# A change to a kernel

A Trainium2 kernel in raw Bass. Each change is traced through the code before it is run; then its result is given, and at the end why.

## The inputs

From the reference program:

~~~python
D_MODEL = 1024
BATCH = 1
SEQ = 2048
DEPTH = 1
DEC_BATCH = 8
DEC_SEQ = 4
PAST_LEN = 4096
PAGE_SIZE = 128
HEAD_DIM = 64
D_ATT = D_MODEL // 2
N_HEADS = D_ATT // HEAD_DIM
N_KV_HEADS = 2
IDX_HEADS = 4
IDX_DIM = 64
TOPK_MAX = 256
Q_BLOCK = 128
N_BUCKETS = 32
MAX_DISTANCE = 128
D_SSD = D_MODEL - D_ATT
SSD_HEAD_DIM = 64
SSD_HEADS = D_SSD // SSD_HEAD_DIM
SSD_GROUPS = 2
D_STATE = 64
CONV_W = 4
CONV_DIM = D_SSD + 2 * SSD_GROUPS * D_STATE
SSD_CHUNK = 128
N_EXPERT_GROUPS = 4
EXPERTS_PER_GROUP = 8
N_EXPERTS = N_EXPERT_GROUPS * EXPERTS_PER_GROUP
TOP_K_INNER = 2
D_EXPERT = D_MODEL // 2
ROW_BLOCK = 128
EPS = 1e-6
SPLIT_SIZES = (D_ATT, N_KV_HEADS * HEAD_DIM, N_KV_HEADS * HEAD_DIM, IDX_HEADS * IDX_DIM, IDX_DIM, IDX_HEADS, D_SSD, CONV_DIM, SSD_HEADS)
IN_DIM = D_ATT + 4 * N_KV_HEADS * HEAD_DIM // 2 + IDX_HEADS * IDX_DIM + IDX_DIM + IDX_HEADS + D_SSD + CONV_DIM + SSD_HEADS
kernel_name = 'hymba_dsa_ssd_hier_moe_step'
~~~

The reference program's inputs, by name, type and shape:

~~~text
x_prompt: float32 [1, 2048, 1024]
x_sample: float32 [8, 4, 1024]
cache_k: float32 [1, 320, 128, 2, 64]
cache_v: float32 [1, 320, 128, 2, 64]
cache_kidx: float32 [1, 320, 128, 64]
state_conv: float32 [1, 8, 3, 768]
state_ssm: float32 [1, 8, 8, 64, 64]
page_table: int32 [8, 32]
rel_bias: float32 [32, 8]
norm1_w: float32 [1, 1024]
w_in: float32 [1, 1024, 2380]
conv_w: float32 [1, 4, 768]
conv_b: float32 [1, 768]
dt_bias: float32 [1, 8]
a_log: float32 [1, 8]
d_skip: float32 [1, 8]
ssd_norm_w: float32 [1, 512]
w_out: float32 [1, 1024, 1024]
norm2_w: float32 [1, 1024]
w_router_group: float32 [1, 1024, 4]
b_router_group: float32 [1, 4]
w_router_expert: float32 [1, 1024, 32]
b_router_expert: float32 [1, 32]
w_gate: float32 [1, 32, 1024, 512]
w_up: float32 [1, 32, 1024, 512]
w_down: float32 [1, 32, 512, 1024]
norm_f_w: float32 [1024]
~~~

## The kernel

This version passes the check below. Parts that the changes do not touch are left out, as marked.

~~~python
from contextlib import ExitStack
import numpy as np
import concourse.bass as bass
from concourse import mybir
F32 = mybir.dt.float32
I32 = mybir.dt.int32
U32 = mybir.dt.uint32
BF16 = mybir.dt.bfloat16
ALU = mybir.AluOpType
ACT = mybir.ActivationFunctionType
AX = mybir.AxisListType
ds = bass.ds
P = 128
D = 1024
KD = D // P
SEQ = 2048
DEC_B, DEC_T = 8, 4
DEC = DEC_B * DEC_T
TOK = SEQ + DEC
TILES = SEQ // P
PAST = 4096
PAGE = 128
NPAGE = PAST // PAGE
KEYS_DEC = PAST + DEC_T
HD = 64
HEADS, KVH, IDXH = 8, 2, 4
TOPK = 256
SSD_H, SSD_G, STATE = 8, 2, 64
CONV_DIM = 768
CT = CONV_DIM // P
XBC0, Z0, DT0 = 1604, 1092, 2372
IN_DIM = 2380
WV0, WI0, WD0, WQI0, WKI0, WZ0, WX0 = 640, 768, 772, 780, 1036, 1100, 1612
NEXP = 32
NGRP = 4
DE = 512
EPS = 1e-6
NEG = -1.0e30
LOW = -1.0e37
LEAD = 64
BR = 32
SHIFT = BR.bit_length() - 1
UPE = LEAD // BR
UNITS = NEXP * UPE
LEAST = 2
UNSURE = (UNITS + LEAST * NEXP) * BR
MAXS = LEAST * NEXP + 2 * -(-(TOK - LEAD - LEAST * BR) // BR)
GROUP = 4
GW = GROUP * P
NG = TILES // GROUP
# ... lines 51 to 56 stand in the diff
MASKN = GW * (NG - 1)
MASKW = sum(GW * (NG - 2) + P * (s + 1) for s in range(GROUP))
def rel_bucket(dist):
    n = np.maximum(dist, 0)
    part = (np.log(np.maximum(n, 1).astype(np.float32) / np.float32(16)) / np.float32(np.log(8.0)) * np.float32(16))
    return np.where(n < 16, n, np.minimum(16 + part.astype(np.int32), 31))
def constants():
    c = {}
    r = np.arange(P)
    c["ident"] = np.eye(P)
    c["upto"] = r[:, None] <= r[None, :]
    c["before"] = r[:, None] < r[None, :]
    c["neg_after"] = np.where(r[:, None] <= r[None, :], 0.0, NEG)
    d = np.arange(DEC)
    same = d[:, None] // DEC_T == d[None, :] // DEC_T
    pad = np.zeros((P, 4 * DEC))
    pad[:DEC, 0:DEC] = same & (d[:, None] <= d[None, :])
    pad[:DEC, DEC:2 * DEC] = same
    pad[:DEC, 2 * DEC:3 * DEC] = np.where(same & (d[:, None] <= d[None, :]), 0.0, NEG)
    pad[:DEC, 3 * DEC:3 * DEC + DEC_B] = d[:, None] // DEC_T == np.arange(DEC_B)[None, :]
    c["dec"] = pad
    c["qpos"] = r[:, None] + P * np.arange(TILES)[None, :]
    rel = np.zeros((P, 384))
    dist = 255 - np.arange(383)
    rel[rel_bucket(dist), np.arange(383)] = 1.0
    rel[BUCKETS:] = 0
    c["bucket_prompt"] = rel
    near = np.zeros((P, NEAR))
    mt = np.zeros((P, DEC_T))
    for t in range(DEC_T):
        key = KEYS_DEC - NEAR + np.arange(NEAR)
        near[t * BUCKETS + rel_bucket(PAST + t - key), np.arange(NEAR)] = 1.0
        mt[t * BUCKETS:(t + 1) * BUCKETS, t] = 1.0
    c["bucket_dec"] = near
    c["t_of_row"] = mt
    c["t_mod"] = r[:, None] % DEC_T == np.arange(DEC_T)[None, :]
    c["dec_adm"] = np.where(np.arange(DEC_T)[None, :] > r[:, None], LOW, 0.0)
    c["dec_adm_t"] = np.where(r[:, None] > np.arange(DEC_T)[None, :], LOW, 0.0)
    c["same_row"] = r[:, None] % DEC == r[None, :] % DEC
    c["seg_before"] = c["same_row"] & (r[:, None] // DEC < r[None, :] // DEC)
    c["p_mod"] = np.stack([r, r % 32, r // 32, r // 64], 1)
    c["iota_e"] = np.broadcast_to(np.arange(NEXP), (P, NEXP))
    c["grp_of_e"] = np.broadcast_to(np.arange(NEXP) // 8, (P, NEXP))
    c["bit_f"] = np.broadcast_to(np.append(2.0 ** np.arange(BITS - 1, -1, -1), 0), (P, BITS + 1))
    tok = r[:, None] + P * np.arange(TILES + 1)[None, :]
    c["tok"] = tok
    cols, at = {}, 0
    arrays = []
    for k, v in c.items():
        v = np.asarray(v, np.float32)
        cols[k] = (at, at + v.shape[1])
        at += v.shape[1]
        arrays.append(v)
    return np.ascontiguousarray(np.concatenate(arrays, 1)), cols
CONST, CCOL = constants()
ROWK = 8
PER = P * ROWK // PAGE
MG = NPAGE // PER
PSEG = PAST // MG
SEG = PSEG + DEC_T
def picks():
    r, c = np.arange(P), np.arange(P)
    p = {}
    shift = np.zeros((P, P + DEC - DEC_T))
    for m in range(MG):
        for h in range(IDXH):
            for t in range(DEC_T):
                shift[32 * m + DEC_T * h + t, DEC - DEC_T + 32 * m + t] = 1.0
    p["shift"] = shift
    p["page"] = r[:, None] // (PAGE // ROWK) == np.arange(PER)[None, :]
    p["row"] = r[:, None] % (PAGE // ROWK)
    p["adm"] = np.where(r[:, None] < 3 * DEC, -3.0e38, np.where(np.arange(DEC_T)[None, :] > r[:, None] % DEC_T, LOW, 0.0))
    p["row_of"] = (r[:, None] // 32 == c[None, :] // 32) & (r[:, None] % DEC_T == c[None, :] % DEC_T)
    p["seq"] = r[:, None] % 32 // DEC_T == np.arange(DEC_B)[None, :]
    cols, at = {}, 0
    for k, v in p.items():
        cols[k] = (at, at + v.shape[1])
        at += v.shape[1]
    return np.ascontiguousarray(np.concatenate([np.asarray(v, np.float32) for v in p.values()], 1)), cols
PICK, PK = picks()
# ... lines 137 to 140 left out
class Alloc:
# ... lines 142 to 154 left out
    def sem(self, name):
        sem = self.nc.alloc_semaphore(name=f"{self.stage}_{name}")
        self.sems.append(sem)
        return sem
# ... lines 159 to 162 left out
def load_gate_up(sp, io, buf, e, sem):
    for n, name in enumerate(("w_gate", "w_up")):
        sp.dma_start(buf[:, :, n, :], io[name][0, e].rearrange("(k p) f -> p k f", p=P)).then_inc(sem, 16)
def load_down(sp, io, buf, e, sem):
    sp.dma_start(buf[:], io["w_down"][0, e].rearrange("(k p) f -> p k f", p=P)).then_inc(sem, 16)
# ... lines 168 to 174 left out
def project(nc, io, keep):
    with Alloc(nc, "pj") as a:
# ... lines 177 to 192 left out
        half = a.sb("half", [P, GROUP])
# ... lines 194 to 332 left out
        def _(pool):
            pool.memset(half[:], -0.5)
            pool.memset(halo[:], 0.0).then_inc(powd, 1)
            pool.wait_ge(powd, 1)
            def normalise(g, parts, subs):
                pool.wait_ge(mean, g + 1)
                pool.tensor_tensor(rstd[0:parts, :], ms[0:parts, :], half[0:parts, :], ALU.pow).then_inc(powd, 1)
# ... lines 340 to 370 left out
        def _(v):
# ... lines 372 to 415 left out
            def index_scores(h, s):
                row = row_of(h, s)
                for kc in range(h + 1):
                    wd = width(h, s, kc)
                    dst = row[:, GW * kc:GW * kc + wd]
                    v.drain()
                    if kc == h:
                        if s:
                            v.memset(dst[:, 0:P * s], 0.0)
                        v.tensor_scalar(dst[:, P * s:wd], keep["before"], LOW, None, ALU.mult)
                    for hd in range(IDXH):
# ... lines 427 to 429 left out
                        if kc < h and hd == 0:
                            v.tensor_scalar(dst, rl[:, hd, 0:wd], weight, None, ALU.mult).then_inc(sc_ok, 1)
                        else:
                            v.scalar_tensor_tensor(dst, rl[:, hd, 0:wd], weight, dst, ALU.mult, ALU.add).then_inc(sc_ok, 1)
# ... lines 434 to 569 left out
        def _(act_e):
# ... lines 571 to 601 left out
            def silu(g, m):
                act_e.wait_ge(conved_p if m % 2 else conved_v, CT // 2 * g + m // 2 + 1)
                buf = act[:, m % 2, :]
                act_e.activation(buf, buf, ACT.Silu).then_inc(silud, 1)
# ... lines 606 to 668 left out
        def _(pe):
# ... lines 670 to 696 left out
            def index_products(h, s, kc):
                wd = width(h, s, kc)
                b = blocks_before(h, s, kc)
                for h0 in (0, 2):
                    if b:
                        pe.wait_ge(relu_ok, IDXH * (b - 1) + h0 + 2)
                    for hd in (h0, h0 + 1):
                        hs = slice(HD * (hd % 2), HD * (hd % 2) + HD)
                        bank = (rw if hd < 2 else zp)[hd % 2]
                        pe.matmul(bank[:, 0:wd], qis[hs, hd // 2, P * s:P * s + P], keep["kiT"][hs, GW * kc:GW * kc + wd],
# ... lines 707 to 784 left out
def ssd_prompt(nc, io, keep):
    with Alloc(nc, "sp") as a:
# ... lines 787 to 789 left out
        after = a.sb("after", [P, P])
        ident_b, mask_b = a.sb("ident_b", [P, P], BF16), a.sb("mask_b", [P, P], BF16)
        half = a.sb("half", [P, 2])
# ... lines 793 to 834 left out
        def _(sp):
# ... lines 836 to 850 left out
            for c in range(NC):
                if 2 <= c < 2 + DEC_B:
                    b = c - 2
                    for half in range(2):
                        sp.dma_start(keep["raw"][:, b, half, :].rearrange("q (g n) -> q g n", g=2),
                                     io["state_ssm"][0, b].rearrange("(g c h) p n -> c (h p) g n", g=2, c=2)[half]).then_inc(keep["raw_in"], 16)
# ... lines 857 to 874 left out
        def _(pool):
            pool.memset(half[:], -0.5)
            pool.wait_ge(prep_v, 4)
            def power(c):
                pool.wait_ge(ms_ok, c + 1)
                pool.tensor_tensor(rstd[:], ms[:], half[:], ALU.pow).then_inc(pow_ok, 1)
# ... lines 881 to 900 left out
        def _(s):
# ... lines 902 to 918 left out
            def decays(c, half):
                s.wait_ge(seg_ok, c + 2)
                s.wait_ge(yd_ok, max(c, 1) if isinstance(c, int) else c)
                for n in range(2):
                    s.activation(dec[:, half, 4 * n:4 * n + 4, :], seg[n][:].rearrange("p (h i) -> p h i", i=P), ACT.Exp).then_inc(dec_ok, 1)
# ... lines 924 to 1130 left out
def ssd_sample(nc, io, keep):
    with Alloc(nc, "sd") as a:
# ... lines 1133 to 1180 left out
        def _(pool):
# ... lines 1182 to 1186 left out
            pool.tensor_tensor(rstd[:], ms[:], keep["half"][0:R, 0:2], ALU.pow).then_inc(pow_ok, 1)
# ... lines 1188 to 1343 left out
def score_sample(nc, io, keep):
    with Alloc(nc, "ss") as a:
# ... lines 1346 to 1413 left out
        def _(v):
# ... lines 1415 to 1422 left out
            for half in range(2):
                for h in range(IDXH):
                    hs = slice(HD * (h % 2), HD * (h % 2) + HD)
                    v.tensor_copy(qib[HD * half:HD * half + HD, :, T * h:T * h + T], keep["qiTd"][hs, h // 2, :].rearrange("p (b t) -> p b t", t=T))
# ... lines 1427 to 1587 left out
def attend_prompt(nc, io, keep):
    with Alloc(nc, "ap") as a:
# ... lines 1590 to 1655 left out
        def use_half(n, half):
            j, c = order[n]
            return piece0[j] + len(pieces(TILE[j])) * c + 2 * n + half
        def before(use):
            for n in range(FIRST):
                for half in range(2):
                    if use_half(n, half) == use:
                        return relu_ok, IDXH * n + 2 * half + 2
# ... lines 1664 to 1824 left out
                    v.tensor_scalar(dst[:, P * s:w], keep["before"], LOW, None, ALU.mult)
# ... lines 1826 to 1985 left out
        def _(pe):
# ... lines 1987 to 1990 left out
            def index_half(n, half):
                s, kc, w = index_block(n)
                use = use_half(n, half)
                if kc == 0 and half == 0:
                    pe.wait_ge(qi_in[s], 16)
                free(use)
                for h in (2 * half, 2 * half + 1):
# ... lines 1998 to 2326 left out
def mix_out(nc, io, keep):
    with Alloc(nc, "mo") as a:
# ... lines 2329 to 2398 left out
        def _(sp):
# ... lines 2400 to 2427 left out
            for t in range(NT):
# ... lines 2429 to 2444 left out
                if t == 3:
                    load_gate_up(sp, io, keep["ew_gu"], 0, keep["ew_gu_in"])
                if t == 6:
                    load_down(sp, io, keep["ew_d"], 0, keep["ew_d_in"])
        @block.gpsimd
        def _(pool):
            with pool.Fori(0, TILES) as t:
                pool.wait_ge(sm["ms_ok"], t + 1)
                pool.tensor_tensor(rstd[:], ms[:], keep["half"][:, 0:1], ALU.pow).then_inc(sm["pow_ok"], 1)
            pool.wait_ge(sm["ms_ok"], NT)
            pool.tensor_tensor(rstd[0:DEC, :], ms[0:DEC, :], keep["half"][0:DEC, 0:1], ALU.pow).then_inc(sm["pow_ok"], 1)
# ... lines 2456 to 2640 left out
            pe.wait_ge(keep["wo_in"], 16 * (KD + 4))
            pe.wait_ge(sm["xn_ok"], 1)
            pe.sem_inc(sm["near_ok"], 2)
            def unit_map(u, par):
                q = slice(0, rows_of(u))
                pe.wait_ge(sm["one_ok"], u + 2)
                pe.sem_inc(sm["go"], 1)
                for k in range(2):
                    mm = pe.matmul(pm[0:BR, 0:UNITS], oneof[q, par, k, :], oneunit[q, par, k].rearrange("p e u -> p (e u)"),
                                   start=isinstance(u, int) and u == 0 and k == 0, stop=isinstance(u, int) and u == TILES and k == 1)
                mm.then_inc(sm["near_ok"], 1)
            def logits(u):
                q = slice(0, rows_of(u))
                pe.wait_ge(sm["xt_ok"], u + 1)
                pe.sem_inc(sm["go"], 1)
                for k in range(KD):
                    mm = pe.matmul(pl[q, 0:LG], xnT[:, k, q], wr[:, k, :], start=(k == 0), stop=(k == KD - 1))
                mm.then_inc(sm["l_ok"], 1)
            def step(t, par, project, route, late):
                if isinstance(t, int) and t == 1:
                    pe.wait_ge(sm["w_in"], 16 * 4)
                if project:
                    rows = rows_of(t)
                    r = slice(0, rows)
                    if rows == DEC:
                        pe.wait_ge(sm["cd_in"], 16)
                        for k in range(4):
                            mm = pe.transpose(tp[:, k * P:k * P + DEC], catd[:, k * P:(k + 1) * P], ident[r, r])
                        mm.then_inc(sm["cd_t"], 1)
                        pe.wait_ge(sm["cd_ok"], 1)
                    else:
                        pe.wait_ge(c_in[par], 8 * (t - par) + 16)
                    if not (isinstance(t, int) and t < 2):
                        pe.wait_ge(sm["h_ok"], t - 1)
                    for n in range(2):
                        if n and route:
                            logits(t - 2)
                        for k in range(KD):
                            if n == 0 and k == 4:
                                pe.wait_ge(sm["ct_ok"], t + 1)
                                pe.sem_inc(sm["go"], 1)
                            att = catT[:, par, k - 4, r] if k >= 4 else catdT[:, k, :] if rows == DEC else catA[:, par, k, :]
                            mm = pe.matmul(po[par][n][r, :], att, wo[:, k, 512 * n:512 * n + 512], start=(k == 0), stop=(k == KD - 1))
                    mm.then_inc(sm["o_ok"], 1)
                elif route:
                    logits(t - 2)
                if route:
                    q = slice(0, rows_of(t - 2))
                    pe.wait_ge(sm["a_ok"], t - 1)
                    pe.sem_inc(sm["go"], 1)
                    pe.matmul(pr[q, 0:NEXP], keep["before"][q, q], A[q, :], start=True, stop=False)
                    pe.matmul(pr[q, 0:NEXP], ones[:, q], Asum[:], start=False, stop=True).then_inc(sm["r_ok"], 1)
                if late:
                    unit_map(t - 3, 1 - par)
            over_steps(pe, step)
            pe.wait_ge(sm["r_cp"], NT)
            pe.matmul(pr[:, 64:64 + NEXP], ones[:], Asum[:], start=True, stop=True).then_inc(sm["tot_ok"], 1)
            unit_map(TILES, TILES % 2)
            for i in range(2 * NT):
                r = slice(0, rows_of(i // 2))
                pe.wait_ge(sm["oh_ok"], i + 1)
                mm = pe.matmul(pl[0:BR, 0:MAXS], onerow[r, i // 2, i % 2, :], oneblk[r, i, :], start=(i == 0), stop=(i == 2 * NT - 1))
            mm.then_inc(sm["map_ok"], 1)
def h_ring(keep, n):
    return (keep["kT"], keep["kiT"])[n // 2][:, D * (n % 2):D * (n % 2) + D]
def final_norm(keep):
    return keep["V"][:].rearrange("p t d -> p (t d)")[:, 0:D]
def experts(nc, io, keep):
    with Alloc(nc, "ex") as a:
        wgu = [keep["ew_gu"], a.sb("wgu", [P, KD, 2, DE]), keep["wo"][:].rearrange("p k (n f) -> p k n f", n=2)]
        wd = [keep["ew_d"], a.sb("wd", [P, DE // P, D])]
        rows = keep["rows"]
        cur = [a.sb(f"cur{n}", [P, 1], I32) for n in range(2)]
        xgF, xg1, xgS = a.sb("xgF", [P, UPE, D // 4]), a.sb("xg1", [P, D // 4]), a.sb("xgS", [P, D // 4])
        xTF, xTS = a.sb("xTF", [P, KD, UPE, BR]), a.sb("xTS", [P, KD, BR])
        sgF, hidF = a.sb("sgF", [P, DE // 2]), a.sb("hidF", [P, DE // 2])
        sgS, hidS = a.sb("sgS", [P, DE // 4]), a.sb("hidS", [P, DE // 4])
        hTF, hTS = a.sb("hTF", [P, 2, 2, LEAD]), a.sb("hTS", [P, 4, BR])
        yF, yS = a.sb("yF", [P, D // 2]), a.sb("yS", [P, D // 4])
        pguF, phF, pyF, pguS, phS, pyS = (a.ps(n) for n in ("pguF", "phF", "pyF", "pguS", "phS", "pyS"))
# ... lines 2721 to 2730 stand in the diff
            hi = eng.value_load(keep["blocks"][0:1, e + 1:e + 2], min_val=LEAST * (e + 1), max_val=MAXS - LEAST * (NEXP - e - 1))
            return eng.Fori(lo + 1, hi)
# ... lines 2733 to 2745 stand in the diff
            for e in range(2, NEXP):
                if e + 1 < NEXP:
                    gate_up(e + 1)
                down(e)
            for t in range(4):
                sp.dma_start(h_ring(keep, t)[:], io["h"][t * P:t * P + P, :]).then_inc(keep["h_in"][t], 16)
            sp.dma_start(final_norm(keep), io["norm_f_w"].unsqueeze(0).to_broadcast([P, D])).then_inc(keep["nf_in"], 16)
        @block.gpsimd
        def _(pool):
            def gather_first(e):
                for u in range(UPE):
                    pool.indirect_dma_start(xgF[:, u, :], None, quarters, bass.IndirectOffsetOnAxis(ap=rows[:, UPE * e + u:UPE * e + u + 1], axis=0)).then_inc(sm["xgF_in"], 16)
            gather_first(0)
            for e in range(NEXP):
                lo = first_small(pool, e)
                if e:
                    pool.wait_ge(sm["xF_ok"], e + 1)
                pool.tensor_copy(cur[0][:], rows[:, ds(lo + UNITS, 1)])
                pool.drain()
                pool.indirect_dma_start(xg1[:], None, quarters, bass.IndirectOffsetOnAxis(ap=cur[0][:, 0:1], axis=0)).then_inc(sm["xgS_in"], 16)
                if e + 1 < NEXP:
                    if e == 0:
                        pool.wait_ge(sm["xF_ok"], 1)
                    gather_first(e + 1)
                with more_small(pool, e, lo) as b:
                    pool.wait_ge(sm["xS_ok"], b)
                    pool.tensor_copy(cur[1][:], rows[:, ds(b + UNITS, 1)])
                    pool.drain()
                    pool.indirect_dma_start(xgS[:], None, quarters, bass.IndirectOffsetOnAxis(ap=cur[1][:, 0:1], axis=0)).then_inc(sm["xgS_in"], 16)
        @block.scalar
        def _(s):
            s.sem_inc(sm["yS_st"], 16)
            s.sem_inc(sm["yS_cp"], 1)
            def gate_small(b):
                s.wait_ge(sm["guS_ok"], 4 * b + 4)
                s.activation(sgS[:], pguS[:, 0:DE // 4], ACT.Silu).then_inc(sm["sgS_ok"], 1)
            def turned_small(b):
                s.wait_ge(sm["hS_t"], b + 1)
                s.activation(hTS[:], phS[:, 0:P].rearrange("p (k t) -> p k t", k=4), ACT.Copy).then_inc(sm["hS_ok"], 1)
            def copy_small(before):
                s.wait_ge(sm["yS_ok"], 4 * before)
                s.wait_ge(sm["yS_st"], 16 * before)
                s.activation(yS[:], pyS[:, 0:D // 4], ACT.Copy).then_inc(sm["yS_cp"], 1)
            def store_small(before):
                row = s.snap(before * BR + (UNITS - 1) * BR)
                s.wait_ge(sm["yS_cp"], before + 1)
                s.dma_start(io["yslot"][ds(row, BR), :].rearrange("r (q c) -> q r c", q=4), yS[:]).then_inc(sm["yS_st"], 16)
            for e in range(NEXP):
                lo = first_small(s, e)
                s.wait_ge(sm["guF_ok"], 2 * e + 2)
                s.activation(sgF[:], pguF[:, 0:DE // 2], ACT.Silu).then_inc(sm["sgF_ok"], 1)
                if e:
                    copy_small(lo)
                s.wait_ge(sm["hF_t"], e + 1)
                s.activation(hTF[:], phF[:, 0:2 * P].rearrange("p (k h t) -> p k h t", k=2, h=2), ACT.Copy).then_inc(sm["hF_ok"], 1)
                if e:
                    store_small(lo)
                gate_small(lo)
                s.wait_ge(sm["yF_ok"], 2 * e + 2)
                if e:
                    s.wait_ge(sm["yF_st"], 16 * e)
                s.activation(yF[:], pyF[:], ACT.Copy).then_inc(sm["yF_cp"], 1)
                turned_small(lo)
                s.wait_ge(sm["yF_cp"], e + 1)
                s.dma_start(io["yslot"][LEAD * e:LEAD * e + LEAD, :].rearrange("r (t c) -> t r c", t=2), yF[:]).then_inc(sm["yF_st"], 16)
                with more_small(s, e, lo) as b:
                    gate_small(b)
                    copy_small(b)
                    turned_small(b)
                    store_small(b)
            n = first_small(s, NEXP)
            copy_small(n)
            store_small(n)
            s.wait_ge(sm["yF_st"], 16 * NEXP)
            s.wait_ge(sm["yS_st"], n * 16 + 16)
            s.sem_inc(sm["go"], 1)
        @block.vector
        def _(v):
            def turn_first(e):
                v.wait_ge(sm["xgF_in"], 16 * UPE * (e + 1))
                v.transpose(xTF[:].rearrange("p k h t -> p h k t"), xgF[:].rearrange("p h (k t) -> p h k t", t=32)).then_inc(sm["xF_ok"], 1)
            def hidden_small(b):
                v.wait_ge(sm["sgS_ok"], b + 1)
                v.tensor_tensor(hidS[:], sgS[:], pguS[:, DE // 4:DE // 2], ALU.mult).then_inc(sm["hidS_ok"], 1)
            turn_first(0)
            for e in range(NEXP):
                lo = first_small(v, e)
                v.wait_ge(sm["xgS_in"], 16 * lo + 16)
                v.transpose(xTS[:], xg1[:].rearrange("p (k t) -> p k t", t=32)).then_inc(sm["xS_ok"], 1)
                v.wait_ge(sm["sgF_ok"], e + 1)
                v.tensor_tensor(hidF[:], sgF[:], pguF[:, DE // 2:DE], ALU.mult).then_inc(sm["hidF_ok"], 1)
                if e + 1 < NEXP:
                    turn_first(e + 1)
                hidden_small(lo)
                with more_small(v, e, lo) as b:
                    v.wait_ge(sm["xgS_in"], 16 * b + 16)
                    v.transpose(xTS[:], xgS[:].rearrange("p (k t) -> p k t", t=32)).then_inc(sm["xS_ok"], 1)
                    hidden_small(b)
        @block.tensor
# ... lines 2845 to 2851 stand in the diff
                        mm = pe.matmul(pguF[LEAD * t:LEAD * t + LEAD, :], xTF[:, k, :, :], wgu[e % 3][:, k, :, 256 * t:256 * t + 256], start=(k == 0), stop=(k == KD - 1))
                        if k == KD - 1:
                            mm.then_inc(sm["guF_ok"], 1)
                        elif k == 0 and t == 0:
                            mm.then_inc(sm["began"], 1)
            def turn(e):
                pe.wait_ge(sm["hidF_ok"], e + 1)
                for k in range(2):
# ... lines 2860 to 2866 stand in the diff
                for k in range(4):
                    for t in range(2):
                        mm = pe.matmul(pyF[LEAD * t:LEAD * t + LEAD, :], hTF[:, k % 2, k // 2, :], wd[e % 2][:, k, 512 * t:512 * t + 512], start=(k == 0), stop=(k == 3))
                        if k == 3:
                            mm.then_inc(sm["yF_ok"], 1)
            def gate_up_small(e):
                for k in range(KD):
                    for q in range(4):
                        mm = pe.matmul(pguS[BR * q:BR * q + BR, 0:DE // 2], xTS[:, k, :], wgu[e % 3][:, k, :, P * q:P * q + P], start=(k == 0), stop=(k == KD - 1))
                        if k == KD - 1:
                            mm.then_inc(sm["guS_ok"], 1)
            def turn_small(b):
                pe.wait_ge(sm["hidS_ok"], b + 1)
                pe.transpose(phS[:, 0:P], hidS[:], ident).then_inc(sm["hS_t"], 1)
            def down_small(before, e):
                pe.wait_ge(sm["hS_ok"], before)
                pe.wait_ge(sm["yS_cp"], before)
                for k in range(4):
                    for q in range(4):
                        mm = pe.matmul(pyS[BR * q:BR * q + BR, 0:D // 4], hTS[:, k, :], wd[e % 2][:, k, 256 * q:256 * q + 256], start=(k == 0), stop=(k == 3))
                        if k == 3:
                            mm.then_inc(sm["yS_ok"], 1)
            for e in range(NEXP):
                lo = first_small(pe, e)
                gate_up(e)
                if e:
                    down_small(lo, e - 1)
                turn(e)
                pe.wait_ge(sm["xS_ok"], lo + 1)
                gate_up_small(e)
                down(e)
                turn_small(lo)
                with more_small(pe, e, lo) as b:
                    pe.wait_ge(sm["xS_ok"], b + 1)
                    gate_up_small(e)
                    down_small(b, e)
                    turn_small(b)
            n = first_small(pe, NEXP)
            down_small(n, NEXP - 1)
def combine(nc, io, keep):
    with Alloc(nc, "co") as a:
        NT, NB = TILES + 1, 4
        ya, yb, o = (a.sb(n, [P, NB, D]) for n in ("ya", "yb", "o"))
        junk = a.sb("junk", [P, D])
        nf = final_norm(keep)
        ssq, ms, rstd = (a.sb(n, [P, NB]) for n in ("ssq", "ms", "rstd"))
        mixed, sq_ok, ms_ok, pow_ok, o_ok = (a.sem(n) for n in ("mixed", "sq_ok", "ms_ok", "pow_ok", "o_ok"))
        h_in = keep["h_in"]
        y_in, st = ([a.sem(f"{n}{i}") for i in range(NB)] for n in ("y_in", "st"))
        block = a.block()
        def rows_of(t):
            return P if t < TILES else DEC
        @block.sync
        def _(sp):
            def load(t):
                rows = rows_of(t)
                sp.dma_start(h_ring(keep, t % NB)[0:rows, :], io["h"][t * P:t * P + rows, :]).then_inc(h_in[t % NB], 16)
            for t in range(NB, NT):
                sp.wait_ge(o_ok, t - NB + 1)
                load(t)
        @block.gpsimd
        def _(pool):
            def gather(t):
                rows = rows_of(t)
                for k, dst in enumerate((ya, yb)):
                    pool.indirect_dma_start(dst[0:rows, t % NB, :], None, io["yslot"],
                                            bass.IndirectOffsetOnAxis(ap=keep["slot"][0:rows, 2 * t + k:2 * t + k + 1], axis=0)).then_inc(y_in[t % NB], 16)
            for t in range(NB):
                gather(t)
            for t in range(NT):
                r, n = slice(0, rows_of(t)), t % NB
                pool.wait_ge(ms_ok, t + 1)
                if t >= NB:
                    pool.wait_ge(o_ok, t - NB + 1)
                pool.tensor_tensor(rstd[r, n:n + 1], ms[r, n:n + 1], keep["half"][r, 0:1], ALU.pow).then_inc(pow_ok, 1)
                if t + NB < NT:
                    gather(t + NB)
        @block.scalar
        def _(s):
            def store(t):
# ... lines 2947 to 2997 left out
INPUTS = ["x_prompt", "x_sample", "cache_k", "cache_v", "cache_kidx", "state_conv", "state_ssm", "page_table", "rel_bias",
          "norm1_w", "w_in", "conv_w", "conv_b", "dt_bias", "a_log", "d_skip", "ssd_norm_w", "w_out", "norm2_w",
          "w_router_group", "b_router_group", "w_router_expert", "b_router_expert", "w_gate", "w_up", "w_down", "norm_f_w"]
# ... lines 3001 to 3010 left out
def trunk_step(nc, io, stages=99):
# ... lines 3012 to 3014 left out
    with Alloc(nc, "keep") as a:
        keep = {
# ... lines 3017 to 3022 left out
            "half": a.sb("half", [P, 32]),
# ... lines 3024 to 3037 left out
        with Alloc(nc, "ini") as b:
# ... lines 3039 to 3044 left out
            def _(v):
                v.memset(keep["dtr"][:], 0.0)
                v.memset(keep["half"][:], -0.5)
# ... lines 3048 to 3066 left out
        with Alloc(nc, "out") as c:
# ... lines 3068 to 3070 left out
            with Alloc(nc, "pre") as b:
                keep["rows"] = b.sb("rows", [P, UNITS + MAXS], I32)
                keep["wo"], keep["wo_in"] = b.sb("wo", [P, KD, D]), b.sem("wo_in")
                keep["ew_gu_in"], keep["ew_d_in"] = b.sem("ew_gu_in"), b.sem("ew_d_in")
                if "attend_sample" in names:
                    attend_sample(nc, io, keep)
                with Alloc(nc, "pre_down") as d:
                    keep["ew_gu"], keep["ew_d"] = d.sb("wgu", [P, KD, 2, DE]), d.sb("wd", [P, DE // P, D])
# ... lines 3079 to 3090 left out
    io, arrays = {}, {}
# ... lines 3092 to 3094 left out
        io[name] = nc.dram_tensor(f"in_{name}", arr.shape, _mybir.dt.from_np(arr.dtype), kind="ExternalInput").ap()
    for name, arr in (("const", CONST), ("pick", PICK), ("keyrow", KEYROW), ("bitrow", BITROW)):
        arrays[f"in_{name}"] = arr
        io[name] = nc.dram_tensor(f"in_{name}", arr.shape, _mybir.dt.from_np(arr.dtype), kind="ExternalInput").ap()
    for name, shape in OUTPUTS:
        io[name] = nc.dram_tensor(f"out_{name}", shape, _mybir.dt.float32, kind="ExternalOutput").ap()
# ... lines 3101 to 3103 left out
~~~

## The check

Each version is built for the chip and then run in the instruction-level simulator with its race detector on. The run must end, and the outputs must be finite and agree with the reference within bounds. A version can fail by a data race, a semaphore race, a deadlock, NaN or inf, wrong values, a read of memory that it has not written, or a refusal by the build. The simulator fills memory that was never written with NaN and refuses most reads of bytes that still belong to an earlier tile. The race detector takes semaphore waits and drains, with what follows from them, as order. Queue order serves between TensorE's matmuls and transposes, except in the row-tile case below; on another engine it does not order a compute instruction's write after an earlier compute instruction's read, whatever the distance. It also counts as data races, when nothing orders them, two engines on one PSUM bank and 32-partition quadrant, reads included; two matmuls from different row tiles of one tiling mode into one bank and quadrant; and two Pool instructions in which different Q7 cores both read or both write the same 16 partitions, the cores being counted from each operand's start partition. A wait on an engine's compute instruction covers its earlier compute instructions. Most reads of SBUF or PSUM bytes last written under another tensor's name are refused, padding included.

## Change 1, to the kernel above

~~~diff
--- before.py
+++ after.py
@@ -51,6 +51,7 @@
 BUCKETS = 32
 BITS = 31
 FREE = 2
+GU_PIECES, D_PIECES, IN_FLIGHT = 16, 8, 4
 NEAR = 132
 SHARE = 2
 MINE = GROUP - SHARE
@@ -2721,10 +2722,14 @@
         names = ("xgF_in", "xF_ok", "began", "guF_ok", "sgF_ok", "hidF_ok", "hF_t", "hF_ok", "yF_ok", "yF_cp", "yF_st",
                  "xgS_in", "xS_ok", "guS_ok", "sgS_ok", "hidS_ok", "hS_t", "hS_ok", "yS_ok", "yS_cp", "yS_st", "go")
         sm = {n: a.sem(n) for n in names}
-        gu_in = [keep["ew_gu_in"], a.sem("gu_in1"), a.sem("gu_in2")]
-        d_in = [keep["ew_d_in"], a.sem("d_in")]
+        gu_in = [[a.sem(f"gu_in{n}{i}") for i in range(IN_FLIGHT)] for n in range(3)]
+        d_in = [[a.sem(f"d_in{n}{i}") for i in range(IN_FLIGHT)] for n in range(2)]
         block = a.block()
         quarters = io["xn2"].rearrange("r (q c) -> (r q) c", q=4)
+        def gu_before(e):
+            return 16 * GU_PIECES // IN_FLIGHT * (e // 3 - (e % 3 == 0))
+        def d_before(e):
+            return 16 * D_PIECES // IN_FLIGHT * (e // 2 - (e % 2 == 0))
         def first_small(eng, e):
             return eng.value_load(keep["blocks"][0:1, e:e + 1], min_val=LEAST * e, max_val=MAXS - LEAST * (NEXP - e))
         def more_small(eng, e, lo):
@@ -2733,13 +2738,23 @@
         @block.sync
         def _(sp):
             def gate_up(e):
+                buf, landed, had = wgu[e % 3], gu_in[e % 3], gu_before(e)
                 if e >= 3:
                     sp.wait_ge(sm["began"], e - 1)
-                load_gate_up(sp, io, wgu[e % 3], e, gu_in[e % 3])
+                for i in range(GU_PIECES):
+                    name, k = ("w_gate", "w_up")[i % 2], i // 2
+                    if i >= IN_FLIGHT:
+                        sp.wait_ge(landed[i % IN_FLIGHT], had + 16 * (i // IN_FLIGHT))
+                    sp.dma_start(buf[:, k, i % 2, :], io[name][0, e, P * k:P * k + P, :]).then_inc(landed[i % IN_FLIGHT], 16)
             def down(e):
+                buf, landed, had = wd[e % 2], d_in[e % 2], d_before(e)
                 if e >= 2:
                     sp.wait_ge(sm["hF_t"], e)
-                load_down(sp, io, wd[e % 2], e, d_in[e % 2])
+                for i in range(D_PIECES):
+                    k, half = i // 2, 512 * (i % 2)
+                    if i >= IN_FLIGHT:
+                        sp.wait_ge(landed[i % IN_FLIGHT], had + 16 * (i // IN_FLIGHT))
+                    sp.dma_start(buf[:, k, half:half + 512], io["w_down"][0, e, P * k:P * k + P, half:half + 512]).then_inc(landed[i % IN_FLIGHT], 16)
             gate_up(1)
             down(1)
             gate_up(2)
@@ -2845,7 +2860,11 @@
         def _(pe):
             ident = keep["ident"]
             def gate_up(e):
-                pe.wait_ge(gu_in[e % 3], 32 * (e // 3 + 1))
+                if e == 0:
+                    pe.wait_ge(keep["ew_gu_in"], 32)
+                else:
+                    for landed in gu_in[e % 3]:
+                        pe.wait_ge(landed, gu_before(e + 3))
                 pe.wait_ge(sm["xF_ok"], e + 1)
                 for k in range(KD):
                     for t in range(2):
@@ -2860,7 +2879,11 @@
                     mm = pe.transpose(phF[:, k * P:(k + 1) * P], hidF[:, k * P:(k + 1) * P], ident)
                 mm.then_inc(sm["hF_t"], 1)
             def down(e):
-                pe.wait_ge(d_in[e % 2], 16 * (e // 2 + 1))
+                if e == 0:
+                    pe.wait_ge(keep["ew_d_in"], 16)
+                else:
+                    for landed in d_in[e % 2]:
+                        pe.wait_ge(landed, d_before(e + 2))
                 pe.wait_ge(sm["hF_ok"], e + 1)
                 if e:
                     pe.wait_ge(sm["yF_cp"], e)
~~~

### Trace

1. The hunks in order.
   - Hunk 1 adds module constants `GU_PIECES, D_PIECES, IN_FLIGHT = 16, 8, 4`.
   - Hunk 2 makes `gu_in` 3 lists of 4 semaphores and `d_in` 2 lists of 4, and adds `gu_before` and `d_before`. The kept semaphores `ew_gu_in` and `ew_d_in` leave these lists.
   - Hunk 3 cuts each expert's loads on SP into 16 pieces for `wgu[e % 3]` and 8 for `wd[e % 2]`, with SP waits on the piece semaphores.
   - Hunk 4 changes the TensorE wait in `gate_up`: expert 0 on `keep["ew_gu_in"]` at 32, others on four semaphores.
   - Hunk 5 does the same in `down`: `keep["ew_d_in"]` at 16, or four semaphores.
   No SBUF or PSUM tensor is added.

2. Arithmetic of `gu_before`. The expression groups left to right: 16·16//4 = 64, times `(e // 3 - (e % 3 == 0))`. Buffer 1: e=1 gives 0, e=4 gives 64, e=31 gives 640. Buffer 2: e=2 gives 0, e=5 gives 64, e=29 gives 576. Buffer 0: e=3 gives 0, e=6 gives 64, e=30 gives 576. Expert 0 adds nothing to the new semaphores, because `mix_out` loads it with `keep["ew_gu_in"]`, so the subtraction for multiples of 3 is right.

3. Do the TensorE targets match the increments? Each semaphore gets pieces i, i+4, i+8, i+12, which is 64 per expert. TensorE waits for `gu_before(e + 3)`: e=1 gives 64, e=3 gives 64·(2−1)=64, e=30 gives 64·(11−1)=640 after the ten experts 3..30, and e=31 gives 64·11=704 after the eleven experts 1..31. All are equal to what was issued. No wait is out of reach or too low.

4. `d_before` has 16·8//4 = 32 as factor, with two pieces per semaphore. e=1: had 0, target `d_before(3)` = 32. e=2: had 0, target 32·(2−1)=32. e=3: had 32, target 64. e=30: target 32·15=480 for fifteen experts. e=31: target 32·16=512 for sixteen. These agree.

5. Piece addresses. For gate/up, i=0 is `w_gate`, k=0; i=1 is `w_up`, k=0; i=15 is `w_up`, k=7. The source `io[name][0, e, P * k:P * k + P, :]` is [128, 512] and the destination `buf[:, k, i % 2, :]` is [128, 512]. The old view `(k p) f -> p k f` put row 128k+p at k, p, and n=0 was gate, so the bytes land in the same places. In the third buffer, the view of `keep["wo"]` is `p k (n f) -> p k n f`, so the slice is contiguous. For down, k = 0..3 and columns 0 or 512: eight [128, 512] pieces covering 512×1024. Every destination element is covered once. Partitions lie in dim 0, the dtype stays F32 on both sides, and SP is an HWDGE issuer that needs no cast here.

6. Can two DMAs in flight share one semaphore? The DMA page of the Trainium skill warns that partial increments of a later DMA can fill an earlier one's count. Within an expert, piece 4 waits for `landed[0] >= had + 16`, piece 8 for had+32, piece 12 for had+48. Each piece is thus issued only after its predecessor on that semaphore has fully landed. Down piece 4 waits for had+16 likewise.

7. Across experts, pieces 0..3 carry no `landed` wait. For gate_up(4), SP first does `sp.wait_ge(sm["began"], 3)`. The increments of `began` come from gate_up(0), (1), (2) on TensorE, and gate_up(1) there stands behind the waits for 64 on all four semaphores of buffer 1. Expert 1's pieces 12..15 have therefore landed, and the TensorE wait has been met before expert 4 can increment. For e=31, `began >= 30` comes from gate_up(29), after gate_up(28) waited for 640. gate_up(3) starts a fresh buffer-0 set.

8. The same question for `wd`. down(3) waits `hF_t >= 3`, incremented last by turn(2). TensorE's down(1), with its waits for 32, comes before turn(2). down(2) uses a fresh set and needs `hF_t >= 2`. For e=31, `hF_t >= 31` is turn(30), after down(29) waited for 480. No increment slips under a pending wait.

9. Are the weights still being read when overwritten? `began` from gate_up(e−2) follows every `gate_up_small(e-3)` in TensorE order, the Fori included. For `wd`, the last reader of expert e−2 is `down_small(lo, e - 2)` in iteration e−1, placed before turn(e−1), which gives `hF_t` = e. A wait on an engine's compute instruction covers its earlier compute instructions, so both hand-overs hold piece by piece.

10. Expert 0: the kept buffers are loaded in `mix_out` by `load_gate_up` (two increments of 16, so 32) and `load_down` (16). Both TensorE waits demand the whole amount. With two DMAs on `ew_gu_in` only the full 32 is used, and that means both have landed. No later increment of either kept semaphore remains in the printed experts code.

11. Could SP now block itself? It waits on its own DMAs, which were already issued and need no further instruction. Queue order is gate_up(1), down(1), gate_up(2), then gate_up(3), down(2), gate_up(4), down(3). gate_up(3) waits `began` 2, which needs buffer 1, plus gate_up(0) and down(0) with their kept loads. down(2) waits turn(1), which needs gate_up(1) and down_small on `wd[0]`. gate_up(4) waits gate_up(2), already loaded, after down(1), already loaded. In the middle, gate_up(16) waits gate_up(14), issued before down(14) and down(15); TensorE reaches gate_up(14) after down(13), also issued. Finally gate_up(31) needs gate_up(29) and down(28), both earlier in SP order. No cycle forms.

12. Semaphore supply: this stage held 22 named plus 3 loading ones and now holds 22+20=42. The core has 256, of which some are reserved. The kept total and the body of `Alloc` are left out, so the sum cannot be formed; growth is 17. The names `gu_in00`..`gu_in23` and `d_in00`..`d_in13` are distinct. At the end every new semaphore has been waited to its final value by TensorE (704, 640, 640; 480, 512), so no increment is outstanding at stage exit.

13. New Python names: `half` inside `down` is a local integer, and `keep["half"]` is not touched. `load_gate_up` and `load_down` are still defined for `mix_out`. The loop variable `landed` in TensorE's functions is local as well.

14. Weighing: the riskiest new access is expert e+3's first four pieces writing `wgu[e % 3]` and incrementing its semaphores with no `landed` wait. It is closed by `sp.wait_ge(sm["began"], e - 1)` behind TensorE's `pe.wait_ge(landed, gu_before(e + 3))`. The counts agree at first, middle and last trips. What remains is the unseen semaphore total. The forecast is a pass.

Verdict before the run: it passes the check (chance of passing: 93 in 100).

### Result

The version passed the check. It also gave the right result on a Trainium2 chip.

## Why change 1 passed

A near version failed with a semaphore race:

~~~text
SemaphoreRace: SP (I-17636) waits for semaphore $149 ex_gu_in1 >= 16, which can be met by SP (I-17631) (incremented it to 16) and also by SP (I-17634) (incremented it to 64): on hardware the wait may pass after either.
~~~

From that version to this one:

~~~diff
--- before.py
+++ after.py
@@ -2723,12 +2723,12 @@
                  "xgS_in", "xS_ok", "guS_ok", "sgS_ok", "hidS_ok", "hS_t", "hS_ok", "yS_ok", "yS_cp", "yS_st", "go")
         sm = {n: a.sem(n) for n in names}
-        gu_in = [keep["ew_gu_in"], a.sem("gu_in1"), a.sem("gu_in2")]
-        d_in = [keep["ew_d_in"], a.sem("d_in")]
+        gu_in = [[a.sem(f"gu_in{n}{i}") for i in range(IN_FLIGHT)] for n in range(3)]
+        d_in = [[a.sem(f"d_in{n}{i}") for i in range(IN_FLIGHT)] for n in range(2)]
         block = a.block()
         quarters = io["xn2"].rearrange("r (q c) -> (r q) c", q=4)
         def gu_before(e):
-            return 16 * GU_PIECES * (e // 3) - (0 if e % 3 else 16 * (GU_PIECES - 2) * min(e, 1))
+            return 16 * GU_PIECES // IN_FLIGHT * (e // 3 - (e % 3 == 0))
         def d_before(e):
-            return 16 * D_PIECES * (e // 2) - (0 if e % 2 else 16 * (D_PIECES - 1) * min(e, 1))
+            return 16 * D_PIECES // IN_FLIGHT * (e // 2 - (e % 2 == 0))
         def first_small(eng, e):
             return eng.value_load(keep["blocks"][0:1, e:e + 1], min_val=LEAST * e, max_val=MAXS - LEAST * (NEXP - e))
@@ -2745,6 +2745,6 @@
                     name, k = ("w_gate", "w_up")[i % 2], i // 2
                     if i >= IN_FLIGHT:
-                        sp.wait_ge(landed, had + 16 * (i - IN_FLIGHT + 1))
-                    sp.dma_start(buf[:, k, i % 2, :], io[name][0, e, P * k:P * k + P, :]).then_inc(landed, 16)
+                        sp.wait_ge(landed[i % IN_FLIGHT], had + 16 * (i // IN_FLIGHT))
+                    sp.dma_start(buf[:, k, i % 2, :], io[name][0, e, P * k:P * k + P, :]).then_inc(landed[i % IN_FLIGHT], 16)
             def down(e):
                 buf, landed, had = wd[e % 2], d_in[e % 2], d_before(e)
@@ -2754,6 +2754,6 @@
                     k, half = i // 2, 512 * (i % 2)
                     if i >= IN_FLIGHT:
-                        sp.wait_ge(landed, had + 16 * (i - IN_FLIGHT + 1))
-                    sp.dma_start(buf[:, k, half:half + 512], io["w_down"][0, e, P * k:P * k + P, half:half + 512]).then_inc(landed, 16)
+                        sp.wait_ge(landed[i % IN_FLIGHT], had + 16 * (i // IN_FLIGHT))
+                    sp.dma_start(buf[:, k, half:half + 512], io["w_down"][0, e, P * k:P * k + P, half:half + 512]).then_inc(landed[i % IN_FLIGHT], 16)
             gate_up(1)
             down(1)
@@ -2861,5 +2861,9 @@
             ident = keep["ident"]
             def gate_up(e):
-                pe.wait_ge(gu_in[e % 3], gu_before(e + 3))
+                if e == 0:
+                    pe.wait_ge(keep["ew_gu_in"], 32)
+                else:
+                    for landed in gu_in[e % 3]:
+                        pe.wait_ge(landed, gu_before(e + 3))
                 pe.wait_ge(sm["xF_ok"], e + 1)
                 for k in range(KD):
@@ -2876,5 +2880,9 @@
                 mm.then_inc(sm["hF_t"], 1)
             def down(e):
-                pe.wait_ge(d_in[e % 2], d_before(e + 2))
+                if e == 0:
+                    pe.wait_ge(keep["ew_d_in"], 16)
+                else:
+                    for landed in d_in[e % 2]:
+                        pe.wait_ge(landed, d_before(e + 2))
                 pe.wait_ge(sm["hF_ok"], e + 1)
                 if e:
~~~

The riskiest point is the throttle on SP, which keeps at most four pieces of one buffer's load in flight. `landed[i % IN_FLIGHT]` gives each of the four its own semaphore. From piece 4 on, piece i is issued only after `had + 16 * (i // IN_FLIGHT)`, that is, after its predecessor on that semaphore has counted in full. The wait can therefore be met by one DMA only.

The near version put all pieces of a buffer on one semaphore and waited for `had + 16 * (i - IN_FLIGHT + 1)`. For expert 1, had is 0, so piece 4 waits for 16 while pieces 0 to 3 can bring 64. The message says just that: `ex_gu_in1 >= 16` can be met by I-17631 (to 16) or I-17634 (to 64), likely pieces 0 and 3.

The deciding rule is in the DMA page of the Trainium skill: the engines of a DMA finish independently and each adds its own +1, so a later DMA's increments can fill an earlier one's count. The message applies it.

Across experts, `sp.wait_ge(sm["began"], e - 1)` and `sp.wait_ge(sm["hF_t"], e)` stand behind TensorE's full waits on all four semaphores. They also protect the buffers: both follow the last matmul that reads the old weights. The targets equal the increments: 64 per semaphore and expert for gate and up, 32 for down.

The trace in hindsight. The forecast was right. Step 6 decided it: it cited the shared-semaphore hazard and showed that each piece waits for its predecessor on the same semaphore. Steps 7 and 8 closed the expert boundary, and steps 2 to 4 the targets; recounted, the final values 640, 704, 640 and 480, 512 hold. Step 12 rested on left-out lines for the semaphore total; the successful build settles that the 17 added semaphores fit.

To carry over. When a load is split into several DMAs in flight with waits on partial progress, check that each wait's semaphore has no DMA outstanding whose increment the wait does not count, unless that DMA was issued only after the counted ones had been waited for, and that the first pieces of the next round are issued only after the previous round's full count was waited for.
